# A change to a kernel

A Trainium2 kernel in raw Bass. Each change is traced through the code before it is run; then its result is given, and at the end why.

## The inputs

From the reference program:

~~~python
D_MODEL = 1024
BATCH = 1
SEQ = 512
DEPTH = 1
HEAD_DIM = 128
DN_HEADS = D_MODEL // 256
DN_WIDTH = DN_HEADS * HEAD_DIM
CONV_WIDTH = 4
CHUNK = 64
SWA_GROUPS = ((128, 1), (512, 4), (2048, 16))
N_GROUPS = 3
SWA_HEADS = D_MODEL // 256
SWA_WIDTH = SWA_HEADS * HEAD_DIM
ROPE_DIM = HEAD_DIM // 4
ROPE_THETA = 500000.0
N_BRANCHES = 2
EPS = 1e-6
NEG_INF = -1e30
IN_SIZES = (3 * DN_WIDTH, DN_WIDTH, DN_HEADS, DN_HEADS,
            N_GROUPS * SWA_WIDTH, N_GROUPS * SWA_WIDTH, N_GROUPS * SWA_WIDTH, SWA_WIDTH,
            N_BRANCHES * D_MODEL)
IN_COLS = sum(IN_SIZES)
DEPTH_2 = 2
N_MEM = 256
GRID_W = 64
Q_BLOCK = 128
NEG_INF_2 = -1e30
D_FF = 2816
MLA_HEADS = 8
MLA_Q_LORA = 256
MLA_KV_LORA = 128
MLA_NOPE = 64
MLA_ROPE = 32
MLA_QK = MLA_NOPE + MLA_ROPE
MLA_V = 64
ROPE_THETA_2 = 10000.0
SWA_HEADS_2 = 4
SWA_KV_HEADS = 2
SWA_GROUP = SWA_HEADS_2 // SWA_KV_HEADS
SWA_DH = 64
SWA_WINDOW = 128
NA_HEADS = 4
NA_DH = 64
NA_KR = 8
NA_KC = 16
MEM_HEADS = 4
def setup_inputs(seed=0):
    out = dict(first_inputs(seed))
    for name, value in second_inputs(seed + 1).items():
        if name != "x":
            out[name + "_2"] = value
    return out
def setup_inputs(seed=0):
    import zlib
    import numpy as np
    out = dict(_drawn_inputs(seed))
    spreads = {}
    factors = {'norm_w': 3.901,
     'dn_dt_bias': 8.0,
     'dn_norm_w': 5.719,
     'q_norm_w': 8.0,
     'k_norm_w': 8.0,
     'ffn1_norm_2': 4.515,
     'mla_q_norm_2': 6.844,
     'mla_kv_norm_2': 3.129,
     'mla_q_gain_2': 6.515,
     'mla_k_gain_2': 6.236,
     'swa_q_gain_2': 8.0,
     'swa_k_gain_2': 8.0,
     'swa_sink_2': 6.525,
     'na_q_gain_2': 8.0,
     'na_k_gain_2': 8.0,
     'mem_norm_x_2': 8.0,
     'mem_norm_m_2': 8.0,
     'mem_q_gain_2': 8.0,
     'mem_k_gain_2': 8.0,
     'ffn2_norm_2': 7.004}
    for name, (base, spread) in spreads.items():
        noise = np.random.default_rng([zlib.crc32(name.encode()), seed]).standard_normal(out[name].shape)
        drawn = base * np.exp(spread * noise) if base else spread * noise
        out[name] = __import__('jax').numpy.asarray(drawn.astype(out[name].dtype))
    for name, factor in factors.items():
        out[name] = (out[name] * factor).astype(out[name].dtype)
    return out
~~~

## The kernel

This version passes the check below. Parts that the changes do not touch are left out, as marked.

~~~python
import itertools
from contextlib import ExitStack, contextmanager
import numpy as np
import concourse.bass as bass
from concourse import mybir
F32 = mybir.dt.float32
F32R = mybir.dt.float32r
ALU = mybir.AluOpType
ACT = mybir.ActivationFunctionType
AX = mybir.AxisListType
P = 128
T = 512
TT = T // P
D = 1024
KT = D // P
EPS = 1e-6
# ... lines 17 to 20 left out
HD = 128
NH = 4
# ... lines 23 to 25 left out
NG = 3
# ... lines 27 to 34 left out
DH = 64
# ... lines 36 to 47 left out
    def ready(self, s, k=1):
        self.count.setdefault((s.name, "ready"), self.credit.get(s.name, 0))
        return self._next((s.name, "ready"), k)
    def passed(self, s, value):
        self.count[(s.name, "ready")] = value
    def free(self, s, k=1):
        return self._next((s.name, "free"), k)
    @contextmanager
    def loop(self, engine, n, ready=(), free=()):
        per = {(s.name, "ready"): k for s, k in ready} | {(s.name, "free"): k for s, k in free}
        for s, _ in ready:
            self.count.setdefault((s.name, "ready"), self.credit.get(s.name, 0))
        before = {k: self.count.get(k, 0) for k in per}
        with engine.Fori(0, n) as turn:
            self.turn, self.per = turn, per
            yield turn
            self.turn, self.per = None, {}
        for k, moved in per.items():
            assert self.count.get(k, 0) - before[k] == moved, (k, self.count.get(k, 0) - before[k], moved)
            self.count[k] = before[k] + n * moved
# ... lines 68 to 89 left out
    def __init__(self, nc, sc, banks, xT, ones, own_h=True, slot=SLOT):
        self.nc, self.banks, self.xT, self.ones = nc, banks, xT, ones
# ... lines 92 to 96 left out
        self.sq = sc.sb("squares", 2, T)
        self.rstd = sc.sb("rstd", T)
        self.w_full = [sc.sem(f"w_full{i}") for i in range(RING)]
        self.strip_done = sc.sem("strip_done", RING)
# ... lines 101 to 106 left out
        self.squared = sc.sem("squared")
# ... lines 108 to 124 left out
def norm_pool(e, seen, sh, src, width=T, wait_x=True, first=False, also=None):
# ... lines 126 to 137 left out
        sq = sh.tile_sq[:, k % 2, 0:width]
# ... lines 139 to 143 left out
def norm_pe(e, seen, sh, width=T):
# ... lines 145 to 159 left out
def norm_act(e, seen, sh, width=T, rstd=None):
# ... lines 161 to 167 left out
def norm_dve(e, seen, sh, src, out, gain, done, width=T, tiles=KT):
# ... lines 169 to 209 left out
        self.w_hi_done = sc.sem("w_hi_done")
        self.w_lo_done = sc.sem("w_lo_done")
# ... lines 212 to 225 left out
        self.w_hi_done = sc.sem("w_hi_done")
        self.w_lo_done = sc.sem("w_lo_done")
# ... lines 228 to 231 left out
def split_strip_act(e, seen, sh, hv, at, width):
    e.wait_ge(sh.w_full[at % RING], seen.ready(sh.w_full[at % RING], 16))
    e.copy(hv.high(at)[:, 0:width], sh.ring[:, at % RING, 0:width]).then_inc(hv.w_hi_done, 1)
def split_strip_dve(e, seen, sh, hv, at, width):
    e.wait_ge(hv.w_hi_done, seen.ready(hv.w_hi_done))
    e.tensor_tensor(hv.low(at)[:, 0:width], sh.ring[:, at % RING, 0:width],
                    hv.high(at)[:, 0:width].bitcast(F32), ALU.subtract).then_inc(hv.w_lo_done, 1)
# ... lines 239 to 245 left out
def halves_here(e, seen, sh, hv, at, mixed=False):
# ... lines 247 to 258 left out
def ffn_pe(e, seen, sh, hv, at, more_norm=None):
# ... lines 260 to 302 left out
def h_high_act(e, sh, gain, done, hi, k, x_written=None):
# ... lines 304 to 306 left out
def h_low_dve(e, seen, sh, hv, gain, k, hi=None, lo=None):
# ... lines 308 to 312 left out
def ffn_act(e, seen, sh, hv, at, next_width=None, next_gain=None, x_before=2, norm=None, next_square=None):
# ... lines 314 to 356 left out
def ffn_dve(e, seen, sh, hv, at, next_width=None, next_gain=None, norm=None, residual=None):
# ... lines 358 to 407 left out
    def __init__(self, sc, sq=None, tmp=None, sum_banks=(2, 3)):
        self.sum_banks = sum_banks
        self.g = sc.sb("gained", 2, T)
        self.sq = sc.sb("job_squares", 2, T) if sq is None else sq
        self.rs = sc.sb("job_rstd", 2, T)
        self.tmp = sc.sb("rope_tmp", T) if tmp is None else tmp
        self.squared = sc.sem("job_squared")
        self.gained = sc.sem("job_gained", 2)
        self.summed = sc.sem("job_summed", 2)
        self.lned = sc.sem("job_lned")
        self.rstd = sc.sem("job_rstd_done", len(sum_banks))
        self.roped = sc.sem("job_roped")
        self.done = sc.sem("job_done", 2)
def jobs_pe_steps(e, seen, sh, jb, at, jobs, hv=None, mixed=False, early=(), sum_banks=None):
    banks = sh.banks
# ... lines 423 to 457 left out
def jobs_pe(e, seen, sh, jb, at, jobs, hv=None, mixed=False):
# ... lines 459 to 461 left out
def jobs_act_steps(e, seen, sh, jb, jobs, hv=None, at=0, early=(), sum_banks=None):
# ... lines 463 to 488 left out
def jobs_act(e, seen, sh, jb, jobs, hv=None, at=0):
    for _ in jobs_act_steps(e, seen, sh, jb, jobs, hv, at):
        pass
def jobs_dve_steps(e, seen, sh, jb, jobs, hv=None, at=0, count_strips=False, early=()):
# ... lines 493 to 547 left out
def jobs_dve(e, seen, sh, jb, jobs, hv=None, at=0):
    for _ in jobs_dve_steps(e, seen, sh, jb, jobs, hv, at):
        pass
def jobs_loop(sh, jb, at, jobs, hv=None):
# ... lines 552 to 596 left out
    banks = sh.banks
# ... lines 598 to 602 left out
        for q, k, nk, bias in units[u]["segs"]:
# ... lines 604 to 656 left out
def attn_act_steps(e, seen, sh, at_, units):
    banks = sh.banks
    seg = [0]
    chunk = [0]
    def exps(u):
# ... lines 662 to 664 left out
        src = at_.sc[:, u % 2, 0:nk] if unit["segs"][0][3] is not None else \
# ... lines 666 to 670 left out
        if unit.get("sink") is not None and unit["last"]:
            e.activation(at_.es[:, s - TT + 1:s + 1], at_.nm[:, s - TT + 1:s + 1], ACT.Exp,
                         bias=unit["sink"]).then_inc(at_.sunk, 1)
# ... lines 674 to 694 left out
def attn_dve_steps(e, seen, sh, at_, units, finish):
    banks = sh.banks
    seg = [0]
    def maxima(u):
# ... lines 699 to 701 left out
        if unit["segs"][0][3] is not None:
# ... lines 703 to 724 left out
            src = at_.sc[:, u % 2, 0:nk]
        else:
            e.wait_ge(at_.scored, seen.ready(at_.scored))
            src = banks[at_.sb_[seg[0] % len(at_.sb_)]][:, 0:nk]
# ... lines 729 to 767 left out
def attn_loop(at_, units, n_store, sinks=0):
# ... lines 769 to 771 left out
    bias = units[0]["segs"][0][3] is not None
# ... lines 773 to 804 left out
def layers_program(nc, banks, xT, const, A, out, stored):
    credit = {}
    with ExitStack() as ctx:
        sc = Scope(nc, ctx, "L", credit)
        c = lambda name: const[:, CONSTS[name][0]:CONSTS[name][0] + CONSTS[name][1]]
        ones, ones64, ident = c("ones"), c("ones64"), c("ident")
        sh = Shared(nc, sc, banks, xT, ones, own_h=False)
        with ExitStack() as ffn_memory:
            hv = Halves(sc, ffn_memory, sh.ring_lo)
        jb = Jobs(sc, hv.tmp, hv.up, (2,))
# ... lines 815 to 850 left out
        v_done = sc.sem("v_done")
# ... lines 852 to 880 left out
        def k_parts(n_strips, ks, cols, src, width=T):
# ... lines 882 to 894 left out
        def plan(layer):
# ... lines 896 to 898 left out
            for h in range(MLA_HEADS):
                tile = 2 * (h % 4)
                mix_jobs.append(dict(parts=[[(0, cq[:, 0, :]), (P, cq[:, 1, :])]], rows=(0, P), width=T,
                                     ones=(ones, QK2), scale=1.0 / QK2, gain=scaled_qg[:, layer, 0:1], rope="own", cos_sin=cs2,
# ... lines 903 to 909 left out
            pair = dict(split=False, rows=(0, P), ones=(ones64, P), scale=1.0 / DH)
# ... lines 911 to 913 left out
            for i in range(4):
                mix_jobs.append(q_job(i, scaled_qg[:, layer, 1 + i // 2:2 + i // 2], h_parts, grid=i >= 2, number=jobs_before + 1 + len(mix_jobs),
                                      zeros=[(qk[DH:P, 2 * i, :], padded), (odd_q[i][0:DH, :], padded)]))
                mix_jobs.append(dict(pair, parts=h_parts, halves=True, width=T, gain=g("swak" if i < 2 else "nak"),
                                     by=sh.rstd, dest=(qk[:, 2 * i + 1, :], P), grid=i >= 2,
                                     number=jobs_before + 1 + len(mix_jobs)))
# ... lines 920 to 928 left out
            def units(kind):
                out = []
                for h in range(MLA_HEADS if kind == "mla" else 4):
                    for t in range(TT):
                        tok = slice(t * P, (t + 1) * P)
                        k0, k1, bias, slot = 0, TT, None, h % 4 * TT + t
                        if kind == "mla":
# ... lines 936 to 938 left out
                            needs = [(jb.done, jobs_before + 2 * h + 2)] + (
                                [(v_done, layer * (2 * TT + 2) + 2 * TT)] if h == 0 else [])
                        else:
# ... lines 942 to 944 left out
                            needs = [(jb.done, jobs_before + 2 * MLA_HEADS + tile + 2), (padded, layer * 8 + tile + 2)]
                        if kind in ("swa", "na"):
                            k0, k1 = max(0, t - 1), min(TT, t + 2)
                        if kind == "swa":
# ... lines 949 to 951 left out
                            bias = swa_bias[:, h, base:base + (k1 - k0) * P]
                        if kind == "na":
                            v = lambda kt, h=h: v_sna[:, kt, h * DH + P:(h + 1) * DH + P]
                            base = (0, 2 * P, 2 * P, 5 * P)[t]
                            bias = na_bias[:, h, base:base + (k1 - k0) * P]
                        if kind == "mem":
                            k1 = NMEM // P
                            v = lambda kt, h=h: v_mem[:, kt, h * DH:(h + 1) * DH]
                            needs = [(jb.done, jobs_before + 2 * MLA_HEADS + 8 + 3 + h // 2)]
                        out.append(dict(segs=[(q, k[:, k0 * P:k1 * P], (k1 - k0) * P, bias)],
                                        vs=[v(kt) for kt in range(k0, k1)], slot=slot, dv=DH,
                                        out=(h // 2 % 2, (h % 2 * TT + t) * DH), first=(h % 2 == 0 and t == 0),
                                        needs=needs if t == 0 and (h % 2 == 0 or kind == "mla") else [],
# ... lines 965 to 989 left out
        with nc.Block() as block:
# ... lines 991 to 1158 left out
            def _(e):
# ... lines 1160 to 1166 left out
                for layer in range(LAYERS):
# ... lines 1168 to 1176 left out
                    def raw_square(k):
                        if k > 0:
                            e.wait_ge(raw_read, seen.free(raw_read))
                        e.activation(sh.sq[:, k % 2, :] if k else raw_sum, xT[:, k, :], ACT.Square,
                                     scale=g("block")[:, k:k + 1]).then_inc(raw_sq, 1)
# ... lines 1182 to 1203 left out
                    def latent_rstd(n, bank, dst):
                        e.wait_ge(sh.sum_mm, seen.ready(sh.sum_mm, n))
                        e.activation(dst[:, :], banks[bank][:, :], ACT.Ln, scale=1.0 / (n * P),
                                     bias=EPS).then_inc(sh.ln_done, 1)
# ... lines 1208 to 1450 left out
            def _(e):
# ... lines 1452 to 1460 left out
                for layer in range(LAYERS):
                    if layer == 0:
                        norm_pool(e, seen, sh, xT, wait_x=False, first=True)
# ... lines 1464 to 1481 left out
CONSTS2 = {}
_n = 0
for _name, _w in (("cos", T), ("sin", T), ("win", NG * T)):
# ... lines 1485 to 1530 stand in the diff
    for lv in range(LEVELS):
        for i in range(TT + 1):
            if i < TT:
                pe.append(("E", lv, i))
                dve.append(("CT", lv, i))
            if i > 0 and lv > 0:
                act.append(("E", lv, i - 1))
                if lv < LEVELS - 1:
                    pe.append(("X", lv, i - 1))
# ... lines 1540 to 1552 left out
def delta_last_reader(name):
    what, rest = name[0], name[1:]
# ... lines 1555 to 1561 left out
V_FIRST = 1 + 16 + 4
def block1_program(nc, banks, xT, x_lo, const, A):
    credit = {}
    with ExitStack() as ctx:
        sc = Scope(nc, ctx, "B", credit)
        c = lambda name: const[:, CONSTS[name][0]:CONSTS[name][0] + CONSTS[name][1]]
        ones, ident = c("ones"), c("ident")
        sh = Shared(nc, sc, banks, xT, ones, slot=KT * P)
        jb = Jobs(sc)
        zs = sc.sb("silu_z", 2 * NH, T)
        val_first = sc.sb("first_values", TT, NH * HD)
        hv = Halves1(sc, sh.ring_lo)
# ... lines 1574 to 1592 left out
        dn, at = place(0, 12, T)
        dn_v, dn_q, dn_k = dn[:, 0:4, :], dn[:, 4:8, :], dn[:, 8:12, :]
        aT, at = place(at, TT, 512)
        LT, at = place(at, TT, 512)
        Dm, at = place(at, TT, 512)
        DT, at = place(at, TT, 512)
        egc, at = place(at, TT, 512)
        kbe, at = place(at, TT, 512)
        kd, at = place(at, TT, 512)
        vb, at = place(at, TT, 512)
        gU, at = place(at, 2, 512)
        bI, at = place(at, 2, 512)
        vnew, state = jb.g, jb.sq
        ba_rows = jb.tmp[0:8, :]
        val, at = place(4 * T, TT, (NG - 1) * 512)
        qk, at = place(at, 12, T)
# ... lines 1609 to 1612 left out
        o_tok, at = place(at, TT, 512)
# ... lines 1614 to 1630 left out
        gn_dve = sc.sem("gate_numbers_dve")
        gn_pe = sc.sem("gate_numbers_pe")
        tap = sc.sem("conv_tap")
        conv_done = sc.sem("conv_done", 3)
        conv_act = sc.sem("conv_silu", 3)
        z_done = sc.sem("z_done", 1)
        pe_s = sc.sem("delta_pe")
        act_s = sc.sem("delta_act")
        dve_s = sc.sem("delta_dve")
# ... lines 1640 to 1642 left out
        v_done = sc.sem("v_done")
# ... lines 1644 to 1658 left out
        renorm_qk = [dict(src=dn[:, 4 + i, :], scale=1.0, factor=HD ** -0.5 if i < 4 else 1.0) for i in range(8)]
        renorm_o = [dict(src=dn[:, i, :], scale=1.0 / HD, factor=g("o")) for i in range(4)]
        sw_jobs = []
        for h in range(NH):
            for gi in range(NG):
                for r in range(2):
                    sw_jobs.append(dict(halves=True, rows=(0, P), width=T, ones=(ones, P), scale=1.0 / HD,
                                        parts=[[(k * P, (sh.h_hi[:, k, :], x_lo[:, k, :])) for k in range(KT)]],
                                        gain=(qg if r == 0 else g("k"))[:, gi:gi + 1], rope="blocks",
# ... lines 1668 to 1673 stand in the diff
                segs, vs = [], []
                for gi in range(NG):
                    k0 = max(0, t - 1) if gi == 0 else 0
                    j = (h % 2 * NG + gi) * 2
                    nk = (t + 1 - k0) * P
                    j0 = (k0 - t + 3) * P
                    segs.append((qk[:, j, t * P:(t + 1) * P], qk[:, j + 1, k0 * P:(t + 1) * P], nk,
                                 win[:, gi, j0:j0 + nk]))
                    v, c0 = (val, (gi - 1) * NH * HD) if gi else (val_first, 0)
                    vs += [v[:, kt, h * HD + c0:(h + 1) * HD + c0] for kt in range(k0, t + 1)]
                sw_units.append(dict(segs=segs, vs=vs, slot=h % 2 * TT + t, dv=HD, out=(0, t * HD), first=(t == 0),
                                     needs=[(jb.done, 2 + 8 + 4 + 6 * (h + 1))] if t == 0 else []))
# ... lines 1686 to 1693 left out
        number = {"pe": {n: i + 1 for i, n in enumerate(pe_order)},
                  "act": {n: i + 1 for i, n in enumerate(act_order)},
                  "dve": {n: i + 1 for i, n in enumerate(dve_order)}}
        sem_of = {"pe": pe_s, "act": act_s, "dve": dve_s}
        def step_wait(e, engine, *name):
            e.wait_ge(sem_of[engine], number[engine][name])
        tok = lambda t: slice(t * P, (t + 1) * P)
        hd = lambda h: slice(h * P, (h + 1) * P)
        with nc.Block() as block:
# ... lines 1703 to 1739 left out
            def _(e):
# ... lines 1741 to 1760 left out
                with seen.loop(e, NH, ready=[(hv.w_lo_done, 4)], free=[(conv_done, 3), (z_done, 1)]):
                    for i in range(4):
                        free = conv_done if i < 3 else z_done
# ... lines 1764 to 1767 left out
                                           k == 0, k == KT - 1)
                        mm.then_inc(sh.strip_done, 1)
                at += 16
                e.wait_ge(gn_dve, 5)
# ... lines 1772 to 1782 stand in the diff
                    cols = slice(k * 512, (k + 1) * 512)
                    return three_mm(e, bank[:, :], sh.h_hi[:, kk, tok(t)], x_lo[:, kk, tok(t)],
                                    hv.high(s)[:, cols], hv.low(s)[:, cols], start, stop)
                def attention_z(n, piece):
                    if piece == 0 and n >= 2:
                        e.wait_ge(z_done, 1 + NH + n - 1)
                    if piece == 0:
                        halves_here(e, seen, sh, hv, z_at + n)
                    for k in (2 * piece, 2 * piece + 1):
                        mm = halves_mm(e, banks[6 + n % 2][:, :], hv, z_at + n, k, sh.h_hi[:, k, :], x_lo[:, k, :],
# ... lines 1793 to 1798 stand in the diff
                            e.wait_ge(z_done, 1 + NH + 3 + t)
                        else:
                            e.wait_ge(v_done, t - 1)
                    for i in (2 * half, 2 * half + 1):
                        if t == 0:
                            halves_here(e, seen, sh, hv, v_at + i)
                        for k in range(2):
                            mm = values_mm(e, banks[6 + t % 2], v_at + i, 2 * i + k, k, t, i == 0 and k == 0,
# ... lines 1807 to 1811 left out
                done = [0]
                def bank_for(*name):
                    i = done[0]
                    assert pe_order[i] == name, (pe_order[i], name)
                    done[0] += 1
                    if bank_before[i] is not None:
# ... lines 1818 to 1824 stand in the diff
                        e.matmul(bank[:, :], ones, src[:, t % 2, :], start=True, stop=True).then_inc(pe_s, 1)
                def keys_times(what, t, b):
                    bank = bank_for(what, t)
# ... lines 1828 to 1835 stand in the diff
                        bank = bank_for(what, t)
# ... lines 1837 to 1846 stand in the diff
                            if lv:
                                step_wait(e, "dve", "DT", lv - 1, i)
                            for h in range(NH):
                                mm = e.matmul(bank[:, hd(h)], gU[:, i % 2, hd(h)],
                                              Dm[:, i, hd(h)] if lv else ident, start=True, stop=True)
                            mm.then_inc(pe_s, 1)
                        if i > 0 and lv > 0:
                            t = i - 1
                            if lv < LEVELS - 1:
                                bank = bank_for("X", lv, t)
                                step_wait(e, "act", "E", lv, t)
# ... lines 1858 to 1862 left out
                            step_wait(e, "act", "E", lv, t)
# ... lines 1864 to 1875 left out
                for ck in range(T // CHUNK):
# ... lines 1877 to 1879 left out
                    if ck:
                        step_wait(e, "dve", "S", ck - 1)
                    step_wait(e, "act", "w", t)
# ... lines 1883 to 1888 left out
                    step_wait(e, "dve", "vn", ck)
# ... lines 1890 to 1895 left out
                        e.matmul(bank[:, cols], state[:, ck % 2, hd(h)], dn_q[:, h, ck * CHUNK:(ck + 1) * CHUNK],
                                 start=True, stop=False)
                        mm = e.matmul(bank[:, cols], vnew[R, ck % 2, hd(h)], aT[R, t, h * P + r:h * P + r + CHUNK],
                                      start=False, stop=True)
# ... lines 1900 to 1918 stand in the diff
                e.wait_ge(at_.o_done, 1 + NH)
                at += 24
                for f in range(NH):
# ... lines 1922 to 1925 left out
                with seen.loop(e, KT // 2, ready=[(hv.w_lo_done, 8)], free=[(merged_done, 2)]):
# ... lines 1927 to 1950 left out
            def _(e):
# ... lines 1952 to 1972 left out
                e.copy(ba_rows[:, :], banks[5][0:8, :]).then_inc(ba_copied, 1)
# ... lines 1974 to 1979 left out
                e.activation(num(BETA), num(T0), ACT.Exp, scale=-1.0).then_inc(gn_act, 1)
                e.wait_ge(gn_dve, 1)
                e.activation(num(T2), num(T2), ACT.Exp).then_inc(gn_act, 1)
                e.wait_ge(gn_act, 3)
                e.activation(num(T2), num(T2), ACT.Ln, bias=1.0).then_inc(gn_act, 1)
                e.activation(num(T3), g("a_log"), ACT.Exp).then_inc(gn_act, 1)
                with seen.loop(e, NH, ready=[(sh.strip_done, 4), (conv_done, 3)] + [(s, 16) for s in sh.w_full]) as it:
                    for i in range(4):
                        e.wait_ge(sh.strip_done, seen.ready(sh.strip_done))
                        split_strip_act(e, seen, sh, hv, 1 + i + 2, KT * P)
                        if i > 0:
                            e.wait_ge(conv_done, seen.ready(conv_done))
                            e.activation(dn[:, it + (4, 8, 0)[i - 1], :], jb_conv(jb, i - 1),
                                         ACT.Silu).then_inc(conv_act, 1)
                    e.activation(zs[:, it, :], banks[3][:, :], ACT.Silu).then_inc(z_done, 1)
                table()
                e.wait_ge(gn_pe, 2)
# ... lines 1997 to 2003 stand in the diff
                    if done[0]:
                        e.wait_ge(act_s, done[0])
                    done[0] += 1
                for t in range(TT):
                    step("decay", t)
                    step_wait(e, "dve", "expo", t)
                    e.activation(Dm[:, t, :], Dm[:, t, :], ACT.Exp).then_inc(act_s, 1)
                    step("exp_gc", t)
                    e.activation(egc[:, t, :], banks[bank_no[number["pe"][("gc_rows", t)] - 1]][:, :],
                                 ACT.Exp).then_inc(act_s, 1)
                def bank_of(*name):
                    step_wait(e, "pe", *name)
                    return banks[bank_no[number["pe"][name] - 1]]
                for lv in range(1, LEVELS):
                    for t in range(TT):
                        step("E", lv, t)
                        if t >= 2:
                            step_wait(e, "pe", "XT", lv, t - 2)
                        elif lv > 1:
                            step_wait(e, "pe", "XT", lv - 1, t + 2)
                        bank = bank_of("E", lv, t)
                        e.copy(bI[:, t % 2, :], bank[:, :]).then_inc(act_s, 1)
                    if lv <= 4:
                        n = lv - 1
                        e.wait_ge(sh.strip_done, seen.ready(sh.strip_done))
                        e.activation(zs[:, NH + n, :], banks[6 + n % 2][:, :], ACT.Silu).then_inc(z_done, 1)
                        split_strip_act(e, seen, sh, hv, V_FIRST - 2 + n, KT * P)
                step_wait(e, "dve", "DT", LEVELS - 1, TT - 1)
# ... lines 2032 to 2034 left out
                for t in range(TT):
                    for what, dst in (("u", Dm), ("w", LT)):
                        step(what, t)
                        bank = bank_of(what, t)
                        e.copy(dst[:, t, :], bank[:, :]).then_inc(act_s, 1)
                for ck in range(T // CHUNK):
                    tile = ck // 2
                    step("o", ck)
                    bank = bank_of("o", ck)
                    e.copy(dn_v[:, :, ck * CHUNK:(ck + 1) * CHUNK],
                           bank[:, 0:NH * CHUNK].rearrange("p (h i) -> p h i", h=NH)).then_inc(act_s, 1)
                    if ck % 2:
                        if tile < TT - 1:
# ... lines 2048 to 2064 stand in the diff
                    e.copy(dn_hi[:, f, :], dn_v[:, f, :]).then_inc(branch_up, 1)
                for f in range(NH):
                    e.wait_ge(oT_done, f + 1)
                    e.copy(swa_hi[:, f, :], o_swaT[:, f, :]).then_inc(branch_up, 1)
                with seen.loop(e, KT // 2, ready=[(sh.strip_done, 8), (merged_sum, 2)] + [(s, 32) for s in sh.w_full],
                               free=[(merged_done, 2)]) as it:
                    for j in range(2):
                        e.wait_ge(merged_done, seen.free(merged_done))
                        for i, buf in enumerate((jb.g, jb.sq, None, None)):
# ... lines 2074 to 2078 left out
                        e.copy(merged_hi[:, it * 2 + j, :], jb.rs[:, 0, :]).then_inc(merged_up, 1)
# ... lines 2080 to 2083 left out
            def _(e):
# ... lines 2085 to 2087 left out
                e.sem_inc(jb.done, 2)
# ... lines 2089 to 2122 left out
                e.wait_ge(gn_dve, 4)
                e.scalar_tensor_tensor(out=num(GATE), in0=num(T2), scalar=-1.0, in1=num(T3), op0=ALU.mult,
                                       op1=ALU.mult).then_inc(gn_dve, 1)
                seen.ready(sh.strip_done)
                seen.ready(tap, 3)
                with seen.loop(e, NH, ready=[(sh.strip_done, 4), (tap, 9), (hv.w_hi_done, 4)],
                               free=[(conv_act, 3)]) as it:
                    for i in range(3):
# ... lines 2131 to 2135 left out
                        for lag in range(1, CONV):
                            e.wait_ge(tap, seen.ready(tap))
                            x = e.scalar_tensor_tensor(out=acc[:, lag:T], in0=ps[:, 0:T - lag],
                                                       scalar=cw(CONV - 1 - lag), in1=acc[:, lag:T],
                                                       op0=ALU.mult, op1=ALU.add)
                            x.then_inc(tap if lag < CONV - 1 else conv_done, 1)
                        split_strip_dve(e, seen, sh, hv, 1 + i + 2, KT * P)
                    seen.ready(sh.strip_done)
                    split_strip_dve(e, seen, sh, hv, 1 + 3 + 2, KT * P)
                seen.ready(sh.strip_done, 4)
                e.wait_ge(gn_act, 7)
# ... lines 2147 to 2155 stand in the diff
                    if done[0]:
                        e.wait_ge(dve_s, done[0])
                    done[0] += 1
                def bank_of(*name):
                    step_wait(e, "pe", *name)
                    return banks[bank_no[number["pe"][name] - 1]]
# ... lines 2162 to 2168 stand in the diff
                    e.tensor_tensor(v3(gU[:, t % 2, :]), over(k1("upper")), per(GATE, t), ALU.mult).then_inc(dve_s, 1)
                    step("bI", t)
# ... lines 2171 to 2190 stand in the diff
                    e.tensor_tensor(aT[:, t, :], bank[:, :], Dm[:, t, :], ALU.mult).then_inc(dve_s, 1)
                    step("qe", t)
                    e.tensor_tensor(dn_q[:, :, tok(t)], dn_q[:, :, tok(t)], v3(egc[:, t, :]),
                                    ALU.mult).then_inc(dve_s, 1)
                    for what, bank_name, dst, n in (("kbe", "k_tok", kbe, BEGC), ("kd", "k_tok", kd, EGR),
                                                    ("vb", "v_tok", vb, BETA)):
                        step(what, t)
                        bank = bank_of(bank_name, t)
                        e.tensor_tensor(v3(dst[:, t, :]), v3(bank[:, :]), per(n, t), ALU.mult).then_inc(dve_s, 1)
                levels = k1("levels").rearrange("p (l i) -> p l i", l=LEVELS)
                for lv in range(LEVELS):
                    for i in range(TT + 1):
                        if i < TT:
                            step("CT", lv, i)
                            if i >= 2:
                                step_wait(e, "pe", "E", lv, i - 2)
                            elif lv:
                                step_wait(e, "pe", "E", lv - 1, i + 2)
                            e.tensor_tensor(v3(gU[:, i % 2, :]), v3(LT[:, i, :]), over(levels[:, lv, :]),
                                            ALU.mult).then_inc(dve_s, 1)
# ... lines 2211 to 2237 left out
                for ck in range(T // CHUNK):
# ... lines 2239 to 2241 left out
                    step_wait(e, "act", "u", t)
                    if ck >= 2:
                        step_wait(e, "pe", "o", ck - 2)
                    bank = bank_of("vn", ck)
                    e.tensor_tensor(vnew[R, ck % 2, :], Dm[R, t, :], bank[R, :], ALU.subtract).then_inc(dve_s, 1)
                    step("S", ck)
                    bank = bank_of("ks", ck)
                    if ck:
                        step_wait(e, "pe", "o", ck - 1)
                    for h in range(NH):
                        x = e.scalar_tensor_tensor(
                            out=state[:, (ck + 1) % 2, hd(h)], in0=state[:, ck % 2, hd(h)],
                            scalar=egc[:, t, h * P + r + CHUNK - 1:h * P + r + CHUNK], in1=bank[:, hd(h)],
                            op0=ALU.mult, op1=ALU.add)
                    x.then_inc(dve_s, 1)
# ... lines 2257 to 2269 stand in the diff
                e.wait_ge(scaled, 1)
                e.wait_ge(tables2, 16)
                take_turns(sw_turns, job=jobs_dve_steps(e, seen, sh, jb, sw_jobs, hv, V_FIRST + 12, True, sw_first),
                           unit=attn_dve_steps(e, seen, sh, at_, sw_units, sw_stores))
# ... lines 2274 to 2319 left out
def layout2(a):
# ... lines 2321 to 2333 left out
    sq, skk, sv = swa[..., :256], swa[..., 256:384], swa[..., 384:]
# ... lines 2335 to 2337 left out
    kk = np.concatenate([skk[..., :64], skk[..., :64], skk[..., 64:], skk[..., 64:]], -1)
# ... lines 2339 to 2374 left out
def layout1(a):
    w = a["w_in"][0]
    o = np.cumsum([0, 1536, 512, 4, 4, 1536, 1536, 1536, 512, 2048])
    qkv, z, b, al, sq, sk, sv, sz, gates = (w[:, o[i]:o[i + 1]] for i in range(9))
# ... lines 2379 to 2432 left out
    for lv in range(6):
# ... lines 2434 to 2440 left out
        banks = psum_banks(nc, ctx)
# ... lines 2442 to 2460 left out
~~~

## The check

Each version is built for the chip and then run in the instruction-level simulator with its race detector on. The run must end, and the outputs must be finite and agree with the reference within bounds. A version can fail by a data race, a semaphore race, a deadlock, NaN or inf, wrong values, a read of memory that it has not written, or a refusal by the build. The simulator fills memory that was never written with NaN and refuses most reads of bytes that still belong to an earlier tile. The race detector takes semaphore waits and drains, with what follows from them, as order. Queue order serves between TensorE's matmuls and transposes, except in the row-tile case below; on another engine it does not order a compute instruction's write after an earlier compute instruction's read, whatever the distance. It also counts as data races, when nothing orders them, two engines on one PSUM bank and 32-partition quadrant, reads included; two matmuls from different row tiles of one tiling mode into one bank and quadrant; and two Pool instructions in which different Q7 cores both read or both write the same 16 partitions, the cores being counted from each operand's start partition. A wait on an engine's compute instruction covers its earlier compute instructions. Most reads of SBUF or PSUM bytes last written under another tensor's name are refused, padding included.

## Change 1, to the kernel above

~~~diff
--- before.py
+++ after.py
@@ -1485,46 +1485,43 @@
     CONSTS2[_name] = (_n, _w)
     _n += _w
 LEVELS = 6
-def renorm_act(e, seen, sh, jb, items):
-    for j in range(len(items) + 1):
-        if j < len(items):
-            e.wait_ge(jb.summed, seen.free(jb.summed))
-            e.activation(sh.sq[:, j % 2, :], items[j]["src"], ACT.Square).then_inc(jb.squared, 1)
-        if j > 0:
-            b = (j - 1) % 2
-            e.wait_ge(jb.summed, seen.ready(jb.summed))
-            e.wait_ge(jb.done, seen.free(jb.done))
-            e.activation(jb.rs[:, b, :], sh.banks[2 + b][:, :], ACT.Ln, scale=items[j - 1]["scale"],
-                         bias=EPS).then_inc(jb.lned, 1)
-            e.wait_ge(jb.lned, seen.ready(jb.lned))
-            e.activation(jb.rs[:, b, :], jb.rs[:, b, :], ACT.Exp, scale=-0.5).then_inc(jb.rstd, 1)
-def renorm_pe(e, seen, sh, jb, items):
-    for j in range(len(items)):
-        e.wait_ge(jb.squared, seen.ready(jb.squared))
-        e.wait_ge(jb.rstd, seen.free(jb.rstd))
-        e.matmul(sh.banks[2 + j % 2][:, :], sh.ones[:, :], sh.sq[:, j % 2, :], start=True,
-                 stop=True).then_inc(jb.summed, 1)
-def renorm_dve(e, seen, sh, jb, items):
-    for j, item in enumerate(items):
-        e.wait_ge(jb.rstd, seen.ready(jb.rstd))
-        e.scalar_tensor_tensor(out=item["src"], in0=item["src"], scalar=item["factor"],
-                               in1=jb.rs[:, j % 2, :], op0=ALU.mult, op1=ALU.mult).then_inc(jb.done, 1)
+def renorm_square(e, seen, sh, jb, items, j):
+    e.wait_ge(jb.summed, seen.free(jb.summed))
+    e.activation(sh.sq[:, j % 2, :], items[j]["src"], ACT.Square).then_inc(jb.squared, 1)
+def renorm_root(e, seen, sh, jb, items, j):
+    e.wait_ge(jb.summed, seen.ready(jb.summed))
+    e.wait_ge(jb.done, seen.free(jb.done))
+    e.activation(jb.rs[:, j % 2, :], sh.banks[2 + j % 2][:, :], ACT.Ln, scale=items[j]["scale"],
+                 bias=EPS).then_inc(jb.lned, 1)
+    e.wait_ge(jb.lned, seen.ready(jb.lned))
+    e.activation(jb.rs[:, j % 2, :], jb.rs[:, j % 2, :], ACT.Exp, scale=-0.5).then_inc(jb.rstd, 1)
+def renorm_sum(e, seen, sh, jb, j):
+    e.wait_ge(jb.squared, seen.ready(jb.squared))
+    e.wait_ge(jb.rstd, seen.free(jb.rstd))
+    e.matmul(sh.banks[2 + j % 2][:, :], sh.ones[:, :], sh.sq[:, j % 2, :], start=True,
+             stop=True).then_inc(jb.summed, 1)
+def renorm_scale(e, seen, jb, item, j):
+    e.wait_ge(jb.rstd, seen.ready(jb.rstd))
+    e.scalar_tensor_tensor(out=item["src"], in0=item["src"], scalar=item["factor"],
+                           in1=jb.rs[:, j % 2, :], op0=ALU.mult, op1=ALU.mult).then_inc(jb.done, 1)
 def delta_banks(pe):
     first = pe.index(("E", 0, 0))
-    number = [i % 8 if i < first else (i - first) % 6 for i in range(len(pe))]
+    number = [(0, 1, 4, 5, 2, 3)[i % 6] if i < first else (i - first) % 6 for i in range(len(pe))]
     before = [max((j for j in range(i) if number[j] == number[i]), default=None) for i in range(len(pe))]
     return number, before
 def delta_order():
     pe, act, dve = [], [], []
-    for t in range(TT):
-        dve += [("gU", t), ("bI", t), ("mask", t)]
-    for t in range(TT):
-        pe += [("gc_rows", t), ("beta_rows", t)]
-        dve += [("expo", t)]
-        act += [("decay", t), ("exp_gc", t)]
-    for t in range(TT):
-        pe.append(("kk", t))
-        dve += [("kk_decay", t), ("LT", t)]
+    dve += [(what, t) for t in range(2) for what in ("gU", "bI")] + [("mask", t) for t in range(TT)]
+    for pair in ((0, 1), (2, 3)):
+        for t in pair:
+            pe += [("gc_rows", t), ("beta_rows", t)]
+            dve += [("expo", t)]
+            act += [("decay", t), ("exp_gc", t)]
+        if pair[0] == 0:
+            dve += [(what, t) for t in range(2, 4) for what in ("gU", "bI")]
+        for t in pair:
+            pe.append(("kk", t))
+            dve += [("kk_decay", t), ("LT", t)]
     for t in range(TT):
         pe += [("qk", t), ("k_tok", t), ("v_tok", t)]
         dve += [("aT", t), ("qe", t), ("kbe", t), ("kd", t), ("vb", t)]
@@ -1668,6 +1665,7 @@
                                         cos=k2("cos"), sin=k2("sin"),
                                         dest=(qk[:, (h % 2 * NG + gi) * 2 + r, :], P)))
         win = k2("win").rearrange("p (g j) -> p g j", g=NG)
+        sw_jobs[0]["needs"], sw_jobs[1]["needs"] = (v_done, 2 * TT + 1), (v_done, 3 * TT)
         sw_units, sw_stores = [], {}
         for h in range(NH):
             for t in range(TT):
@@ -1772,11 +1770,6 @@
                 e.wait_ge(tables, 16)
                 e.matmul(banks[7][:, 0:16], k1("upper"), num(GATE), start=True, stop=True).then_inc(gn_pe, 1)
                 e.matmul(banks[7][:, 16:32], k1("later"), num(GATE), start=True, stop=True).then_inc(gn_pe, 1)
-                e.wait_ge(z_done, 1 + NH)
-                e.wait_ge(conv_done, 3 + 3 * NH)
-                renorm_pe(e, seen, sh, jb, renorm_qk)
-                e.wait_ge(jb.done, 2 + 8)
-                e.wait_ge(gn_dve, 7)
                 z_at, v_at = at, at + 4
                 assert v_at == V_FIRST
                 def values_mm(e, bank, s, kk, k, t, start, stop):
@@ -1793,6 +1786,10 @@
                                        k == 0, k == KT - 1)
                     if piece == 3:
                         mm.then_inc(sh.strip_done, 1)
+                e.wait_ge(z_done, 1 + NH)
+                for piece in range(3):
+                    attention_z(0, piece)
+                e.wait_ge(conv_done, 3 + 3 * NH)
                 def first_values(t, half):
                     if half == 0:
                         if t < 2:
@@ -1818,7 +1815,7 @@
                         engine, reader = delta_last_reader(pe_order[bank_before[i]])
                         step_wait(e, engine, *reader)
                     return banks[bank_no[i]]
-                for t in range(TT):
+                def gate_rows(t):
                     for what, src, need in (("gc_rows", gU, "gU"), ("beta_rows", bI, "bI")):
                         bank = bank_for(what, t)
                         step_wait(e, "dve", need, t)
@@ -1828,8 +1825,22 @@
                     for h in range(NH):
                         mm = e.matmul(bank[:, hd(h)], dn_k[:, h, tok(t)], b[:, h, tok(t)], start=True, stop=True)
                     mm.then_inc(pe_s, 1)
-                for t in range(TT):
-                    keys_times("kk", t, dn_k)
+                for j in range(8):
+                    renorm_sum(e, seen, sh, jb, j)
+                    if j == 3:
+                        attention_z(0, 3)
+                    if j in (4, 5):
+                        gate_rows(j - 4)
+                e.wait_ge(gn_dve, 7)
+                attention_z(1, 0)
+                e.wait_ge(jb.done, 2 + 8)
+                for pair in ((0, 1), (2, 3)):
+                    if pair[0]:
+                        for t in pair:
+                            gate_rows(t)
+                    for t in pair:
+                        keys_times("kk", t, dn_k)
+                    attention_z(1, 1 + pair[0] // 2)
                 for t in range(TT):
                     keys_times("qk", t, dn_q)
                     for what, a in (("k_tok", dn_k), ("v_tok", dn_v)):
@@ -1837,10 +1848,11 @@
                         for h in range(NH):
                             mm = e.transpose(bank[:, hd(h)], a[:, h, tok(t)], ident)
                         mm.then_inc(pe_s, 1)
+                attention_z(1, 3)
                 for lv in range(LEVELS):
                     for i in range(TT + 1):
-                        if 1 <= lv <= 4 and i < 4:
-                            attention_z(lv - 1, i)
+                        if lv in (2, 3) and i < 4:
+                            attention_z(lv, i)
                         if i < TT:
                             bank = bank_for("E", lv, i)
                             step_wait(e, "dve", "CT", lv, i)
@@ -1900,19 +1912,22 @@
                     mm.then_inc(pe_s, 1)
                 step_wait(e, "act", "o", T // CHUNK - 1)
                 step_wait(e, "dve", "S", T // CHUNK - 1)
-                renorm_pe(e, seen, sh, jb, renorm_o)
                 at += 8
                 e.wait_ge(v_done, seen.ready(v_done, TT))
-                with seen.loop(e, NG - 1, ready=[(hv.w_lo_done, 4), (v_done, TT)]):
+                for it in range(NG - 1):
+                    if it:
+                        e.wait_ge(jb.rstd, 2 + 8 + 4)
                     for i in range(4):
                         halves_here(e, seen, sh, hv, at + i)
                         for k in range(2):
                             for t in range(TT):
-                                mm = values_mm(e, banks[4 + t], at + i, 2 * i + k, k, t, i == 0 and k == 0,
+                                mm = values_mm(e, banks[4 - 4 * it + t], at + i, 2 * i + k, k, t, i == 0 and k == 0,
                                                i == 3 and k == 1)
                         mm.then_inc(sh.strip_done, 1)
-                    e.wait_ge(v_done, seen.ready(v_done, TT))
-                at += 8
+                        if it == 0:
+                            for j in ((0, 1), (2,), (3,), ())[i]:
+                                renorm_sum(e, seen, sh, jb, j)
+                    at += 4
                 e.wait_ge(jb.done, 2 + 8 + 4)
                 take_turns(sw_turns, job=jobs_pe_steps(e, seen, sh, jb, at, sw_jobs, hv, False, sw_first, (2,)),
                            unit=attn_pe_steps(e, seen, sh, at_, sw_units, ident))
@@ -1997,7 +2012,11 @@
                 e.activation(num(EGC), banks[7][:, 0:16], ACT.Exp).then_inc(gn_act, 1)
                 e.activation(num(EGR), banks[7][:, 16:32], ACT.Exp).then_inc(gn_act, 1)
                 e.wait_ge(conv_act, 3 + 3 * NH)
-                renorm_act(e, seen, sh, jb, renorm_qk)
+                for j in range(9):
+                    if j < 8:
+                        renorm_square(e, seen, sh, jb, renorm_qk, j)
+                    if j > 0:
+                        renorm_root(e, seen, sh, jb, renorm_qk, j - 1)
                 done = [0]
                 def step(*name):
                     assert act_order[done[0]] == name, (act_order[done[0]], name)
@@ -2048,17 +2067,24 @@
                             e.wait_ge(v_mm, tile + 1)
                         else:
                             e.wait_ge(sh.strip_done, seen.ready(sh.strip_done, 4))
-                            for i in range(2):
-                                split_strip_act(e, seen, sh, hv, V_FIRST + 4 + i, KT * P)
+                            split_strip_act(e, seen, sh, hv, V_FIRST + 4, KT * P)
                         e.copy(val_first[:, tile, :], banks[6 + tile % 2][:, :]).then_inc(v_done, 1)
+                split_strip_act(e, seen, sh, hv, V_FIRST + 5, KT * P)
                 e.wait_ge(act_s, len(act_order))
-                renorm_act(e, seen, sh, jb, renorm_o)
-                with seen.loop(e, NG - 1, ready=[(sh.strip_done, 4)] + [(s, 16) for s in sh.w_full]) as it:
+                renorm_square(e, seen, sh, jb, renorm_o, 0)
+                renorm_square(e, seen, sh, jb, renorm_o, 1)
+                for it in range(NG - 1):
                     for i in range(4):
                         e.wait_ge(sh.strip_done, seen.ready(sh.strip_done))
-                        split_strip_act(e, seen, sh, hv, V_FIRST + 4 + i + 2, KT * P)
+                        split_strip_act(e, seen, sh, hv, V_FIRST + 4 + 4 * it + i + 2, KT * P)
+                        if it == 0 and i == 0:
+                            for j in range(2):
+                                renorm_root(e, seen, sh, jb, renorm_o, j)
+                                renorm_square(e, seen, sh, jb, renorm_o, 2 + j)
+                        if it == 0 and i in (1, 2):
+                            renorm_root(e, seen, sh, jb, renorm_o, i + 1)
                     for t in range(TT):
-                        e.copy(val[:, t, bass.ds(it * 512, 512)], banks[4 + t][:, :]).then_inc(v_done, 1)
+                        e.copy(val[:, t, it * 512:(it + 1) * 512], banks[4 - 4 * it + t][:, :]).then_inc(v_done, 1)
                 take_turns(sw_turns, job=jobs_act_steps(e, seen, sh, jb, sw_jobs, hv, V_FIRST + 12, sw_first, (2,)),
                            unit=attn_act_steps(e, seen, sh, at_, sw_units))
                 for f in range(NH):
@@ -2147,9 +2173,7 @@
                 e.wait_ge(tables, 16)
                 e.tensor_scalar(num(NGC), banks[7][:, 0:16], -1.0, None, ALU.mult).then_inc(gn_dve, 1)
                 e.tensor_tensor(num(BEGC), num(BETA), num(EGC), ALU.mult).then_inc(gn_dve, 1)
-                renorm_dve(e, seen, sh, jb, renorm_qk)
                 e.wait_ge(gn_dve, 7)
-                e.wait_ge(jb.done, 2 + 8)
                 done = [0]
                 def step(*name):
                     assert dve_order[done[0]] == name, (dve_order[done[0]], name)
@@ -2162,7 +2186,7 @@
                 v3 = lambda ap: ap.rearrange("p (h i) -> p h i", h=NH)
                 over = lambda ap: ap.unsqueeze(1).to_broadcast([P, NH, P])
                 per = lambda i, t: spread(ab[:, i, t * NH:(t + 1) * NH], P)
-                for t in range(TT):
+                def gate_blocks(t):
                     step("gU", t)
                     if t >= 2:
                         step_wait(e, "pe", "gc_rows", t - 2)
@@ -2171,20 +2195,30 @@
                     if t >= 2:
                         step_wait(e, "pe", "beta_rows", t - 2)
                     e.tensor_tensor(v3(bI[:, t % 2, :]), over(ident), per(BETA, t), ALU.mult).then_inc(dve_s, 1)
+                gate_blocks(0)
+                gate_blocks(1)
+                for t in range(TT):
                     step("mask", t)
                     e.tensor_tensor(v3(Dm[:, t, :]), over(k1("causal")), per(NGC, t), ALU.add).then_inc(dve_s, 1)
-                for t in range(TT):
-                    step("expo", t)
-                    bank = bank_of("gc_rows", t)
-                    e.tensor_tensor(Dm[:, t, :], bank[:, :], Dm[:, t, :], ALU.add).then_inc(dve_s, 1)
-                for t in range(TT):
-                    step("kk_decay", t)
-                    step_wait(e, "act", "exp_gc", t)
-                    bank = bank_of("kk", t)
-                    e.tensor_tensor(LT[:, t, :], bank[:, :], Dm[:, t, :], ALU.mult).then_inc(dve_s, 1)
-                    step("LT", t)
-                    bank = bank_of("beta_rows", t)
-                    e.tensor_tensor(LT[:, t, :], bank[:, :], LT[:, t, :], ALU.mult).then_inc(dve_s, 1)
+                for j in range(8):
+                    renorm_scale(e, seen, jb, renorm_qk[j], j)
+                e.wait_ge(jb.done, 2 + 8)
+                for pair in ((0, 1), (2, 3)):
+                    for t in pair:
+                        step("expo", t)
+                        bank = bank_of("gc_rows", t)
+                        e.tensor_tensor(Dm[:, t, :], bank[:, :], Dm[:, t, :], ALU.add).then_inc(dve_s, 1)
+                    if pair[0] == 0:
+                        gate_blocks(2)
+                        gate_blocks(3)
+                    for t in pair:
+                        step("kk_decay", t)
+                        step_wait(e, "act", "exp_gc", t)
+                        bank = bank_of("kk", t)
+                        e.tensor_tensor(LT[:, t, :], bank[:, :], Dm[:, t, :], ALU.mult).then_inc(dve_s, 1)
+                        step("LT", t)
+                        bank = bank_of("beta_rows", t)
+                        e.tensor_tensor(LT[:, t, :], bank[:, :], LT[:, t, :], ALU.mult).then_inc(dve_s, 1)
                 for t in range(TT):
                     step("aT", t)
                     bank = bank_of("qk", t)
@@ -2257,13 +2291,15 @@
                 for i in range(2):
                     split_strip_dve(e, seen, sh, hv, V_FIRST + 4 + i, KT * P)
                 e.wait_ge(dve_s, len(dve_order))
-                renorm_dve(e, seen, sh, jb, renorm_o)
+                for i in range(4):
+                    split_strip_dve(e, seen, sh, hv, V_FIRST + 4 + i + 2, KT * P)
+                    for j in ((0, 1), (2,), (3,), ())[i]:
+                        renorm_scale(e, seen, jb, renorm_o[j], j)
                 e.wait_ge(jb.done, 2 + 8 + 4)
                 for h in range(NH):
                     e.tensor_tensor(dn_v[:, h, :], dn_v[:, h, :], zs[:, h, :], ALU.mult).then_inc(gated, 1)
-                with seen.loop(e, NG - 1, ready=[(hv.w_hi_done, 4)]):
-                    for i in range(4):
-                        split_strip_dve(e, seen, sh, hv, V_FIRST + 4 + i + 2, KT * P)
+                for i in range(4):
+                    split_strip_dve(e, seen, sh, hv, V_FIRST + 8 + i + 2, KT * P)
                 seen.ready(sh.strip_done, 12)
                 seen.free(jb.done, 12)
                 seen.ready(jb.squared, 12)
~~~

### Trace

1. Inventory, in diff order.
- renorm_act/pe/dve become renorm_square/root/sum/scale: sh.sq, jb.rs, banks 2 and 3, squared, summed, lned, rstd, done.
- delta_banks: numbers before ("E",0,0) come from (0,1,4,5,2,3). delta_order goes by pairs.
- sw_jobs[0] and [1] get needs on v_done, 9 and 12.
- PE: attention_z(0) and (1) move earlier (banks 6, 7); gate_rows goes among the renorm sums; attention_z(2), (3) sit at levels 2 and 3; the values loop is unrolled, with turn 1 in banks 0 to 3 and the sums inside turn 0.
- ACT: renorm_qk pieces; split 26 after the chunk loop; unrolled values.
- DVE: gate blocks and masks before renorm_qk; pairs; renorm_o among splits 27 to 30; splits 31 to 34 after gating.

2. Arithmetic of the helpers. ACT keeps square(j), root(j-1) for j = 0..8, as before. Eight and four calls move each counter exactly as before. jb.rstd and jb.done start at 2, so after twelve items both stand at 14.

3. Do the emitted orders match the lists? PE list: gc0 beta0 gc1 beta1 kk0 kk1 gc2 beta2 gc3 beta3 kk2 kk3, then qk, k_tok, v_tok four times. PE code: gate_rows(0), (1) at j = 4, 5, kk0 kk1, gate_rows(2), (3), kk2 kk3. Equal. DVE list: gU0 bI0 gU1 bI1, mask0..3, expo0 expo1, gU2 bI2 gU3 bI3, kk_decay0 LT0 kk_decay1 LT1, expo2 expo3, kk_decay2 LT2 and so on. The code gives the same. ACT keeps decay, exp_gc for t = 0..3. The asserts in `bank_for` and `step` hold.

4. Banks, 24 entries before E: gc0 0, beta0 1, gc1 4, beta1 5, kk0 2, kk1 3, gc2 0, beta2 1, gc3 4, beta3 5, kk2 2, kk3 3, qk0 0, k_tok0 1, v_tok0 4, qk1 5, k_tok1 2, v_tok1 3; the last six (qk2 to v_tok3) take 0,1,4,5,2,3. Does any reuse wait on something later? beta2 needs the reader of beta0, LT0, which needs kk0, already issued. gc2 needs exp_gc0, after expo0, which needs gc0. qk1 needs LT3, which needs kk3, issued. E(0,0) takes bank 0 after qk2, reader aT2. delta_last_reader's body is left out, but these are the same reader kinds the passing order used. No cycle.

5. First uses without a predecessor. gc0 in bank 0 and beta0 in bank 1 follow `e.wait_ge(conv_done, 3 + 3 * NH)`. kk0 and kk1 take banks 2 and 3, last read by ACT's Ln of items 6 and 7; `e.wait_ge(jb.done, 2 + 8)` stands before the pair loop and closes that. Bank 5 was read by the ba_rows copy, before the gate numbers that gn_dve 5 follows. Any earlier users of banks 4 and 6 are left out.

6. gU and bI have two slots. gU2 rewrites slot 0 after `step_wait(e, "pe", "gc_rows", t - 2)`; bI2 waits on beta_rows 0. gU0 needs GATE, mask needs NGC, and `e.wait_ge(gn_dve, 7)` precedes them. CT(0,0) rewrites gU slot 0, last read by gc_rows 2; DVE passed bank_of("gc_rows", 2) at expo2. These writes land past the 12 tiles of dn, so the renormalisation still in flight is not touched.

7. Can the renorm section stall? PE at j = 4 waits for gU0; DVE makes it before its first renorm_scale and needs gn_act, gn_dve and tables. ACT root(2) needs scale(0), which comes right after mask3. PE sum(4) needs root(2). All advance. DVE's expo0 comes after eight scales, and gc0 was issued by then.

8. attention_z(0) in bank 6 uses strip 17; the conv loop splits 1+i+2 onwards over 16 turns, so strips 3 to 18 are split before it ends. The matmuls may start at once. attention_z(1) goes to bank 7, whose gate columns were read by ACT (EGC, EGR) and DVE (NGC). PE waits gn_dve 7 first, and DVE reached 6 and 7 only after gn_act 7. Closed.

9. attention_z(2) now runs at PE level 2 with strip 19. ACT splits 19 at the end of its level 1, after strip_done for strip 17, and its E(1,3) copy needs only PE level 1. `z_done, 1 + NH + n - 1` with n = 2 means z0's Silu of bank 6, also there. DVE's split of 19 is in left-out lines 2211 to 2237; at the end of DVE level 1 it depends only on PE level 1 and ACT. A position deeper in DVE level 2 would be dangerous, but no printed line shows it. attention_z(3) uses strip 20, split at ACT level 2, bank 7 after z1's Silu. Strip 21 still follows strip 19's completion.

10. Chunk tail. ACT waits once for four more counts of strip_done, splits 25, copies val_first tile 3, later splits 26. Strips 21 to 24 are done, so neither half slot has a reader. DVE takes 25, 26 in the same order.

11. Values turn 0. PE's at is 25. Banks 4 to 7: v_done 4 frees 6 and 7; act "o" last and dve "S" last free 4 and 5. i = 0: strip 25, then sums 0 and 1 (squares already issued by ACT). ACT: split 27, root 0, square 2, root 1, square 3. DVE: split 27, scales 0 and 1. i = 1: strip 26, sum 2; ACT split 28, root 2 (needs scale 0, already ahead of DVE's split 28). i = 2: strip 27, sum 3; ACT split 29, root 3. i = 3: split 30. The order closes without a cycle.

12. Turn 1: `e.wait_ge(jb.rstd, 2 + 8 + 4)` = 14, so Ln has read banks 2 and 3 before values enter banks 0 to 3. ACT meanwhile reads banks 4 to 7. ACT and DVE both split 31..34; at becomes 33 = V_FIRST + 12, as the jobs expect. val covers 4T to 12T, exactly dn_q and dn_k; ACT's wait on all act_s covers PE's last reads of them. dn_v at 0 to 4T stays separate for scaling and gating.

13. The removed PE waits for v_done 8 and 12 are replaced by needs. 9 = 4+4+1 frees bank 0 and all of 4 to 7; 12 frees 1 to 3. If job 0 projects into bank 0, job 1 into bank 1, and job 0's sum (bank 2) follows job 1's projection, this fits. Is `needs` honoured for jobs, and as one tuple? jobs_pe_steps is left out at that point; nothing printed contradicts it. Attention units read val only after jobs are done, behind the wait for 12.

14. Weighing. No printed line gives an unordered pair or a cycle. The riskiest new access is the values' second turn into banks 2 and 3, closed by the jb.rstd wait for 14; its hand-over to the jobs rests on the needs values 9 and 12. Remaining doubts are that hidden handling, where a slip would be a data race, and DVE's hidden split of strip 19, where a slip would be a deadlock. The forecast is a pass.

Verdict before the run: it passes the check (chance of passing: 83 in 100).

### Result

The version passed the check.

## Why change 1 passed

A near version deadlocked:

~~~text
DeadlockException: Deadlock detected!
simulate(): machine quiescent with 7 timeline(s) still parked — deadlock:
  Core 0: PE waits for DVE, DVE waits for PE.
  The program has branches, so an instruction said to be still to come may never run.
  Core 0: PE is stuck at I-599 (EventSemaphore, just before kernel.py:1827): B_delta_dve (Sem159) is 16 and must be >= 18. DVE I-4375 (TensorTensor, kernel.py:2204) would add 1, but DVE is stuck at it; 111 more instructions would add to it.
[cut]
~~~

From that version to this one (the hunks that bear on the fault; 4 others are left out):

~~~diff
--- before.py
+++ after.py
@@ -1507,18 +1507,20 @@
 def delta_banks(pe):
     first = pe.index(("E", 0, 0))
-    number = [(i - first) % 6 for i in range(len(pe))]
+    number = [(0, 1, 4, 5, 2, 3)[i % 6] if i < first else (i - first) % 6 for i in range(len(pe))]
     before = [max((j for j in range(i) if number[j] == number[i]), default=None) for i in range(len(pe))]
     return number, before
 def delta_order():
     pe, act, dve = [], [], []
-    for t in range(TT):
-        dve += [("gU", t), ("bI", t), ("mask", t)]
-    for t in range(TT):
-        pe += [("gc_rows", t), ("beta_rows", t)]
-        dve += [("expo", t)]
-        act += [("decay", t), ("exp_gc", t)]
-    for t in range(TT):
-        pe.append(("kk", t))
-        dve += [("kk_decay", t), ("LT", t)]
+    dve += [(what, t) for t in range(2) for what in ("gU", "bI")] + [("mask", t) for t in range(TT)]
+    for pair in ((0, 1), (2, 3)):
+        for t in pair:
+            pe += [("gc_rows", t), ("beta_rows", t)]
+            dve += [("expo", t)]
+            act += [("decay", t), ("exp_gc", t)]
+        if pair[0] == 0:
+            dve += [(what, t) for t in range(2, 4) for what in ("gU", "bI")]
+        for t in pair:
+            pe.append(("kk", t))
+            dve += [("kk_decay", t), ("LT", t)]
     for t in range(TT):
         pe += [("qk", t), ("k_tok", t), ("v_tok", t)]
@@ -1821,5 +1816,5 @@
                         step_wait(e, engine, *reader)
                     return banks[bank_no[i]]
-                for t in range(TT):
+                def gate_rows(t):
                     for what, src, need in (("gc_rows", gU, "gU"), ("beta_rows", bI, "bI")):
                         bank = bank_for(what, t)
@@ -1831,7 +1826,20 @@
                         mm = e.matmul(bank[:, hd(h)], dn_k[:, h, tok(t)], b[:, h, tok(t)], start=True, stop=True)
                     mm.then_inc(pe_s, 1)
-                attention_z(1, 1)
-                for t in range(TT):
-                    keys_times("kk", t, dn_k)
+                for j in range(8):
+                    renorm_sum(e, seen, sh, jb, j)
+                    if j == 3:
+                        attention_z(0, 3)
+                    if j in (4, 5):
+                        gate_rows(j - 4)
+                e.wait_ge(gn_dve, 7)
+                attention_z(1, 0)
+                e.wait_ge(jb.done, 2 + 8)
+                for pair in ((0, 1), (2, 3)):
+                    if pair[0]:
+                        for t in pair:
+                            gate_rows(t)
+                    for t in pair:
+                        keys_times("kk", t, dn_k)
+                    attention_z(1, 1 + pair[0] // 2)
                 for t in range(TT):
                     keys_times("qk", t, dn_q)
@@ -2192,18 +2196,28 @@
                         step_wait(e, "pe", "beta_rows", t - 2)
                     e.tensor_tensor(v3(bI[:, t % 2, :]), over(ident), per(BETA, t), ALU.mult).then_inc(dve_s, 1)
+                gate_blocks(0)
+                gate_blocks(1)
+                for t in range(TT):
                     step("mask", t)
                     e.tensor_tensor(v3(Dm[:, t, :]), over(k1("causal")), per(NGC, t), ALU.add).then_inc(dve_s, 1)
-                for t in range(TT):
-                    step("expo", t)
-                    bank = bank_of("gc_rows", t)
-                    e.tensor_tensor(Dm[:, t, :], bank[:, :], Dm[:, t, :], ALU.add).then_inc(dve_s, 1)
-                for t in range(TT):
-                    step("kk_decay", t)
-                    step_wait(e, "act", "exp_gc", t)
-                    bank = bank_of("kk", t)
-                    e.tensor_tensor(LT[:, t, :], bank[:, :], Dm[:, t, :], ALU.mult).then_inc(dve_s, 1)
-                    step("LT", t)
-                    bank = bank_of("beta_rows", t)
-                    e.tensor_tensor(LT[:, t, :], bank[:, :], LT[:, t, :], ALU.mult).then_inc(dve_s, 1)
+                for j in range(8):
+                    renorm_scale(e, seen, jb, renorm_qk[j], j)
+                e.wait_ge(jb.done, 2 + 8)
+                for pair in ((0, 1), (2, 3)):
+                    for t in pair:
+                        step("expo", t)
+                        bank = bank_of("gc_rows", t)
+                        e.tensor_tensor(Dm[:, t, :], bank[:, :], Dm[:, t, :], ALU.add).then_inc(dve_s, 1)
+                    if pair[0] == 0:
+                        gate_blocks(2)
+                        gate_blocks(3)
+                    for t in pair:
+                        step("kk_decay", t)
+                        step_wait(e, "act", "exp_gc", t)
+                        bank = bank_of("kk", t)
+                        e.tensor_tensor(LT[:, t, :], bank[:, :], Dm[:, t, :], ALU.mult).then_inc(dve_s, 1)
+                        step("LT", t)
+                        bank = bank_of("beta_rows", t)
+                        e.tensor_tensor(LT[:, t, :], bank[:, :], LT[:, t, :], ALU.mult).then_inc(dve_s, 1)
                 for t in range(TT):
                     step("aT", t)
~~~

The place most easily broken is PSUM bank reuse among the gate rows. `bank_for` makes each new step wait for the last reader of its bank's previous occupant. That reader must not depend on a PE step still to come.

In the near version, `number = [(i - first) % 6 ...]` gives `("beta_rows", 3)`, index 7, bank 1, which held `("beta_rows", 0)`. Its last reader is `("LT", 0)`: 12 gate and mask steps, 4 expo, then `kk_decay` 0 as 17 and `LT` 0 as 18. The message says "is 16 and must be >= 18". DVE is stuck at line 2204, which by the near diff's numbering is the `kk_decay` multiply, step 17; since the message has it waiting for PE, the wait is that of `bank_of("kk", t)`, and PE issues kk 0 only after beta_rows 3.

In this version the pair order puts kk 0 and kk 1 at indices 4 and 5. `("beta_rows", 2)`, index 7, again takes bank 1 and waits for `LT` 0, now step 16, whose kk 0 is already issued. `("beta_rows", 3)`, index 9, bank 5, waits for `LT` 1, with kk 1 issued.

The permutation `(0, 1, 4, 5, 2, 3)` keeps the first four rows out of banks 2 and 3, which `renorm_sum` still uses; `e.wait_ge(jb.done, 2 + 8)` guards kk 0 and kk 1 there. The deciding rule, last reader before reuse, comes from the code; the message shows the cycle.

The trace in hindsight. The forecast was right. Step 4 decided it: it recounted the banks and noted that beta2 "needs the reader of beta0, LT0, which needs kk0, already issued", which is exactly the dependency the near version breaks. Step 5 closed banks 2 and 3 with the `jb.done` wait. One detail in step 8 is wrong: the conv loop runs `NH`, that is 4, turns with four splits each, not 16 turns; its strips 3 to 18 are right, so its conclusion stands. Step 4's reader kinds rest on the left-out body of `delta_last_reader`; the near version's "must be >= 18" fits LT 0. Step 9 rested on the unseen DVE split of strip 19, step 13 on the unseen handling of `needs` in the jobs; the pass settles both doubts for the simulator, not for the chip.

To carry over. When PSUM banks are assigned round-robin over a reordered list of steps, check for each reuse that the previous occupant's last reader depends only on TensorE steps issued before the reuse.
